# A change to a kernel

A Trainium2 kernel in raw Bass. Each change is traced through the code before it is run; then its result is given, and at the end why.

## The inputs

From the reference program:

~~~python
D_MODEL = 1024
BATCH = 1
SEQ = 256
DEPTH = 2
GRID_W = 64
CTX_LEN = 256
HEAD_DIM = 64
A_HEADS = 4
A_VDIM = 2 * HEAD_DIM
A_WIDTH = A_HEADS * A_VDIM
B_HEADS = 8
B_KV_HEADS = 2
B_REP = B_HEADS // B_KV_HEADS
B_WIDTH = B_HEADS * HEAD_DIM
A_Q_COLS = A_HEADS * 2 * HEAD_DIM
A_K_COLS = A_HEADS * 2 * HEAD_DIM
A_V_COLS = A_WIDTH
B_Q_COLS = B_HEADS * HEAD_DIM
B_K_COLS = B_KV_HEADS * HEAD_DIM
B_V_COLS = B_KV_HEADS * HEAD_DIM
IN_COLS = A_Q_COLS + A_K_COLS + A_V_COLS + B_Q_COLS + B_K_COLS + B_V_COLS
IN_SPLITS = (A_Q_COLS,
             A_Q_COLS + A_K_COLS,
             A_Q_COLS + A_K_COLS + A_V_COLS,
             A_Q_COLS + A_K_COLS + A_V_COLS + B_Q_COLS,
             A_Q_COLS + A_K_COLS + A_V_COLS + B_Q_COLS + B_K_COLS)
MIX_WIDTH = A_WIDTH + B_WIDTH
CONV_WIDTH = 3
MLP_HIDDEN = 4 * D_MODEL
ROPE_THETA = 10000.0
ROPE_FREQS = HEAD_DIM // 4
Q_BLOCK = 128
N_EVEN = (DEPTH + 1) // 2
N_ODD = DEPTH // 2
N_MOD = 6
EPS = 1e-6
DEPTH_2 = 1
def setup_inputs(seed=0):
    out = dict(first_inputs(seed))
    for name, value in second_inputs(seed + 1).items():
        if name != "x":
            out[name + "_2"] = value
    return out
def setup_inputs(seed=0):
    import zlib
    import numpy as np
    out = dict(_drawn_inputs(seed))
    spreads = {}
    factors = {'diff_lambda': 8.0,
     'diff_subln_g': 8.0,
     'q_norm_g': 8.0,
     'k_norm_g': 8.0,
     'conv_b': 8.0,
     'moba_q_gain_2': 5.832,
     'moba_k_gain_2': 4.59,
     'ffn_norm_g_2': 8.0,
     'peer_w_q_2': 3.982,
     'peer_sub_keys_2': 3.956,
     'peer_u_2': 4.364,
     'peer_v_2': 3.966}
    for name, (base, spread) in spreads.items():
        noise = np.random.default_rng([zlib.crc32(name.encode()), seed]).standard_normal(out[name].shape)
        drawn = base * np.exp(spread * noise) if base else spread * noise
        out[name] = __import__('jax').numpy.asarray(drawn.astype(out[name].dtype))
    for name, factor in factors.items():
        out[name] = (out[name] * factor).astype(out[name].dtype)
    return out
~~~

## The kernel

This version passes the check below. Parts that the changes do not touch are left out, as marked.

~~~python
from contextlib import ExitStack, contextmanager
import numpy as np
import concourse.bass as bass
from concourse import mybir
F32 = mybir.dt.float32
F32R = mybir.dt.float32r
U32 = mybir.dt.uint32
ALU = mybir.AluOpType
ACT = mybir.ActivationFunctionType
AX_X = mybir.AxisListType.X
P = 128
T = 256
D = 1024
KC = D // P
# ... lines 15 to 18 left out
LAM_INIT = 0.2
EPS = 1e-6
HEAD = 64
SCALE = HEAD ** -0.5
N_EXP = 128
TOPK = 16
# ... lines 25 to 31 stand in the diff
          ("conv_in", 24), ("conv_out", 8), ("mlp1", 64), ("in2_qk", 16), ("in2_v", 12), ("in2_gates", 24),
          ("ret_out", 8), ("moba_out", 4), ("out2", 8), ("peer_q", 16), ("peer_keys", 2),
          ("peer_u", N_EXP), ("peer_v", N_EXP)]
FIRST_UNIT = {}
N_UNITS = 0
for _name, _n in STAGES:
    FIRST_UNIT[_name] = N_UNITS
    N_UNITS += _n
SPLIT_STAGES = ("mlp0", "conv_in", "mlp1", "in2_qk", "in2_v", "in2_gates", "peer_q", "peer_u", "peer_v")
# ... lines 41 to 50 left out
CONST = {}
N_CONST = 0
for _name, _n in (("ident", P), ("mean_d", P), ("mean_64", P), ("mean_128", P), ("rot_2d", P), ("rot_1d", P),
                  ("iota", P), ("iota16", TOPK), ("cos_2d", T), ("sin_2d", T), ("cos_1d", T), ("sin_1d", T)):
    CONST[_name] = N_CONST
    N_CONST += _n
# ... lines 57 to 62 stand in the diff
    def add(self, k=1):
        self.n += k
        return self.now()
    def now(self):
        return self.n if self.i is None else self.i * self.per + self.n
@contextmanager
def rolled(eng, trips, counts):
    was = {c: c.n for c, _ in counts}
    with eng.Fori(0, trips) as i:
        for c, per in counts:
            c.i, c.per = i, per
        yield i
        for c, per in counts:
            assert c.n - was[c] == per, (c.n, was[c], per)
    for c, per in counts:
        c.i, c.n = None, was[c] + per * trips
def build(nc, stream, x_t, ctx_t, params, consts, decay, lam_in, rel_bias, onehot, dist_mask, bias_rows, out):
    with ExitStack() as ctx:
        at = {}
        def sb(name, shape, dt=F32):
# ... lines 83 to 90 stand in the diff
        ring_hi = sb("ring_hi", [P, RING, UNIT], F32R)
        arena = sb("arena", [P, N_EXP * T])
        late = sb("late", [P, 4096])
        resid = sb("resid", [P, KC, T])
        h = sb("h", [P, KC, T])
        par = sb("par", [P, N_PARAM])
        cst = sb("cst", [P, N_CONST])
# ... lines 98 to 107 stand in the diff
        def const(name, n=P):
            return cst[:, CONST[name]:CONST[name] + n]
        def area(at, *shape):
            size = int(np.prod(shape))
            a = arena[:, at:at + size]
            if len(shape) == 2:
                a = a.rearrange("p (a b) -> p a b", b=shape[1])
            if len(shape) == 3:
                a = a.rearrange("p (a b c) -> p a b c", b=shape[1], c=shape[2])
# ... lines 117 to 129 left out
        h_hi_3 = late_r[:, :].rearrange("p (a b) -> p a b", a=KC)
# ... lines 131 to 159 left out
        act_e = area(0, N_EXP, T)
        QUARTER = 3 * N_EXP * T // 4
        sco = area(QUARTER, 2, 16, P)
        cand = area(QUARTER + 4096, 8, TOPK * TOPK)
        hot = area(QUARTER + 6144, P, TOPK)
        mod_row = late[:, 2048:3072].rearrange("p (b n) -> p b n", b=2)
        bias = late[:, 0:2048].rearrange("p (h k) -> p h k", h=8)
        rowbuf = late[:, 3072:3072 + DIST]
        relb = late[:, 3456:3464]
        lamb = late[:, 3464:3720].rearrange("p (a n) -> p a n", a=4)
# ... lines 170 to 180 stand in the diff
        best_v = late[:, 3584:3712].rearrange("p (h k) -> p h k", h=8)
        best_u = late[:, 3712:3840].bitcast(U32)
# ... lines 183 to 189 stand in the diff
        sc1p = small[:, 104:120].rearrange("p (k c) -> p k c", c=2)
        gs, bs = small[:, 120:128], small[:, 128:136]
# ... lines 192 to 197 stand in the diff
        units_begun = sem("units_begun")
        full = [sem(f"full{b}") for b in range(8)]
        emptied = [sem(f"emptied{b}") for b in range(8)]
        params_in = sem("params_in")
        inputs = sem("inputs")
        bias_in = sem("bias_in")
# ... lines 204 to 228 left out
        lam_sum = sem("lam_sum")
        mod_cols = sem("mod_cols")
        row_ready = sem("row_ready")
        row_out = sem("row_out")
        dec_in = sem("dec_in")
        block1_done = sem("block1_done")
# ... lines 235 to 248 stand in the diff
            return value if i is None else i * per + value
        def unit_hi(act, u, i=None):
            s = u % RING
            act.wait_ge(landed[s], at_trip(i, 16 * TRIP // RING, 16 * (u // RING + 1)))
            act.activation(ring_hi[:, s, :], ring[:, s, :], ACT.Copy).then_inc(hi_ready, 1)
        def unit_lo(eng, u, i=None):
            s = u % RING
            eng.wait_ge(hi_ready, at_trip(i, TRIP, SPLIT_NO[u]))
            eng.tensor_tensor(ring_lo[:, s, :], ring[:, s, :], ring_hi[:, s, :],
                              ALU.subtract).then_inc(lo_ready[s], 1)
        block = ctx.enter_context(nc.Block())
        @block.tensor
        def _(pe):
            fills = [Count() for _ in range(8)]
            n_h, n_h_lo = Count(), Count()
            n_centred, n_squared, n_summed = Count(), Count(), Count()
            def start_fill(b):
                if fills[b].i is not None:
                    assert fills[b].n > 0
                if fills[b].n:
                    pe.wait_ge(emptied[b], fills[b].now())
# ... lines 270 to 278 left out
            def k_tile(u, rhs, bank, i=None):
                w = unit(u, i)
                start_fill(bank)
                for kc in range(KC):
                    r = rhs(kc)
                    n = r.shape[-1]
# ... lines 285 to 287 left out
                m.then_inc(full[bank], 1)
                fills[bank].add()
            def h_tile(u, h_hi, bank, i=None, first=False):
                w_hi, w_lo = split_unit(u, i)
                start_fill(bank)
                for w, x in ((w_hi, h_hi), (w_hi, h_lo), (w_lo, h_hi)):
                    if first and x is h_lo:
                        pe.wait_ge(h_lo_ready, n_h_lo.now())
                    if w is w_lo:
                        wait_unit_lo(u, i)
                    for kc in range(KC):
                        begin = w is w_hi and x is h_hi and kc == 0
                        m = pe.matmul(ps[:, bank, 0:T], w[:, kc * P:(kc + 1) * P], x[:, kc, :], start=begin,
                                      stop=w is w_lo and kc == KC - 1)
                        if begin:
                            m.then_inc(units_begun, 1)
                m.then_inc(full[bank], 1)
                fills[bank].add()
            def ones_sum(name, src, bank, n):
# ... lines 307 to 310 left out
                m.then_inc(full[bank], 1)
                fills[bank].add()
            def one(bank, lhs, rhs, shape):
                start_fill(bank)
                pe.matmul(shape, lhs, rhs, start=True, stop=True).then_inc(full[bank], 1)
                fills[bank].add()
            def wait_h():
                pe.wait_ge(h_dve, n_h.add())
                pe.wait_ge(h_act, n_h.now())
# ... lines 320 to 324 left out
            def ada_rows(u, i=None, between=None):
                for g in range(2):
# ... lines 327 to 335 left out
                    m.then_inc(full[4 + g], 1)
# ... lines 337 to 339 left out
                for g in range(2):
                    pe.wait_ge(emptied[4 + g], fills[4 + g].now())
# ... lines 342 to 345 left out
                    m.then_inc(full[6 + g], 1)
# ... lines 347 to 350 left out
            def ada_units(m):
# ... lines 352 to 361 left out
                if m % 2 == 1:
                    t.then_inc(full[7], 1)
                    fills[7].add()
            def ada_columns():
                pe.wait_ge(emptied[7], fills[7].now())
# ... lines 367 to 369 left out
                t.then_inc(full[7], 1)
# ... lines 371 to 376 left out
            def projections(src, wide):
# ... lines 378 to 396 left out
                m.then_inc(full[6], 1)
                fills[6].add()
            def v_units(u, n_units, lhs, n_tok):
                for tt in range(n_tok):
                    start_fill(tt)
                for k4 in range(4):
                    w = unit(u + k4)
                    for k2 in range(2):
                        kc = 2 * k4 + k2
                        for tt in range(n_tok):
# ... lines 407 to 410 left out
                            elif kc == KC - 1:
                                m.then_inc(full[tt], 1)
                for tt in range(n_tok):
                    fills[tt].add()
            def h_v_units(u, h_hi):
                for tt in range(2):
                    start_fill(tt)
                for k4 in range(4):
                    w_hi, w_lo = split_unit(u + k4)
                    for w, x in ((w_hi, h_hi), (w_hi, h_lo), (w_lo, h_hi)):
                        if w is w_lo:
                            wait_unit_lo(u + k4)
                        for k2 in range(2):
                            kc = 2 * k4 + k2
                            for tt in range(2):
# ... lines 426 to 431 left out
                                elif w is w_lo and kc == KC - 1:
                                    m.then_inc(full[tt], 1)
# ... lines 434 to 436 left out
            def attention(n_maps, scores, keys_of, at_t, values, between=None):
                for m in range(n_maps + 1):
# ... lines 439 to 442 left out
                    if m >= 1:
# ... lines 444 to 449 left out
                        t.then_inc(full[b], 1)
                        fills[b].add()
                        if k % 2 == 1:
                            pe.wait_ge(emptied[4], fills[4].now())
                            pe.wait_ge(emptied[5], fills[5].now())
# ... lines 455 to 457 left out
            pe.wait_ge(emptied[4], fills[4].now())
            pe.wait_ge(emptied[5], fills[5].now())
# ... lines 460 to 480 left out
            def values_a(hd):
# ... lines 482 to 486 left out
                m.then_inc(full[b], 1)
# ... lines 488 to 495 left out
            def values_b(hd):
# ... lines 497 to 503 left out
                if g == 1:
                    m.then_inc(full[b], 1)
# ... lines 506 to 522 left out
            def mean_half(half, bank, src, ready, count):
# ... lines 524 to 528 left out
                if half == 1:
                    m.then_inc(full[bank], 1)
# ... lines 531 to 539 left out
            def rows_in(u, i, w_hi, w_lo, x_hi, x_lo, x_lo_ready, x_no, first, last):
                for w, x in ((w_hi, x_hi), (w_lo, x_hi), (w_hi, x_lo)):
# ... lines 542 to 546 left out
                    for n in range(KC):
# ... lines 548 to 551 left out
                        elif end and n % 2 == 1:
                            m.then_inc(full[n // 2], 1)
# ... lines 554 to 606 left out
            pe.wait_ge(emptied[4], fills[4].now())
            pe.wait_ge(emptied[5], fills[5].now())
# ... lines 609 to 621 left out
            for hd in range(9):
                if hd < 8:
# ... lines 624 to 627 left out
                    pe.matmul(ps[:, b, T:T + P], zz[r, 4 + hd // 2, P:T], zz[r, hd // 2, P:T],
                              start=True, stop=True).then_inc(full[b], 1)
                    fills[b].add()
                if hd >= 1:
# ... lines 632 to 637 left out
                    pe.matmul(ps[:, b, P:T], rv[:, 1, k * P:(k + 1) * P], sdec[:, k % 2, T:T + P], start=False,
                              stop=True, skip_group_check=True).then_inc(full[b], 1)
# ... lines 640 to 656 left out
            def values_m(hd):
# ... lines 658 to 661 left out
                r = slice(HEAD * g, HEAD * (g + 1))
# ... lines 663 to 666 left out
                if g == 1:
                    m.then_inc(full[b], 1)
# ... lines 669 to 674 left out
            for n in range(4):
                w = unit(FIRST_UNIT["moba_out"] + n)
                for half in range(2):
# ... lines 678 to 684 left out
                    m.then_inc(full[b], 1)
                    fills[b].add()
            mark["moba_out"] = (fills[4].n, fills[5].n)
# ... lines 688 to 691 left out
            with rolled(pe, 2, [(fills[4], 4), (fills[5], 4)]) as i:
                for n in range(8):
                    h_tile(FIRST_UNIT["peer_q"] + n, h_hi_3, 4 + n % 2, i, n == 0)
            pe.wait_ge(emptied[4], fills[4].now())
            pe.wait_ge(emptied[5], fills[5].now())
            for un in range(2):
                w = unit(FIRST_UNIT["peer_keys"] + un)
                for tt in range(2):
                    for g4 in range(2):
                        b = 2 * tt + g4
                        start_fill(b)
                        for q in range(4):
                            hc = 8 * un + 4 * g4 + q
                            m = pe.matmul(ps[:, b, q * P:(q + 1) * P], qp[:, hc, tt * P:(tt + 1) * P],
                                          w[:, (hc % 8) * P:(hc % 8 + 1) * P], start=True, stop=True)
                            if tt == 0 and g4 == 0 and q == 0:
# ... lines 708 to 718 stand in the diff
                for tt in range(2):
# ... lines 720 to 743 stand in the diff
                        m.then_inc(units_begun, 1)
                wait_unit_lo(u, i)
                for n in range(KC):
                    m = pe.matmul(ps[:, n, 0:T], w_lo[:, n * P:(n + 1) * P], e_hi[:, e % 4, :], start=False,
# ... lines 748 to 755 stand in the diff
            with rolled(pe, N_EXP // 8 - 2, []) as i:
                for e in range(8):
                    expert_rows(8 + e, i)
            for e in range(N_EXP - 8, N_EXP):
                expert_rows(e, last=e == N_EXP - 1)
        @block.scalar
        def _(act):
            drains = {4: Count(), 5: Count()}
            steps = Count()
            act.dma_start(par[:, :], params).then_inc(params_in, 16)
            for dst, src in ((relb[0:32, :], rel_bias), (oneh[0:32, :], onehot), (dmask[0:8, :], dist_mask),
                             (lamb, lam_in), (cst[:, :], consts), (resid[:, :, :], x_t), (z, ctx_t)):
                act.dma_start(dst, src).then_inc(inputs, 16)
# ... lines 769 to 774 left out
            act.dma_start(bias_rows, rowbuf[0:8, :].unsqueeze(1).broadcast_to([8, P, DIST])).then_inc(row_out, 16)
            def drain(b, dst, func=ACT.Copy, n=T, **kw):
                act.wait_ge(full[b], drains[b].add())
                act.activation(dst, ps[:, b, 0:n], func, **kw).then_inc(emptied[b], 1)
            with rolled(act, EARLY_ADA // 8, [(drains[4], 1), (drains[5], 1)]):
                for g in range(2):
                    act.wait_ge(full[4 + g], drains[4 + g].add())
                    act.activation(mod_row[0:2, g, :], ps[0:2, 4 + g, :], ACT.Copy).then_inc(emptied[4 + g], 1)
            act.wait_ge(row_out, 16)
            toeplitz = bass.AP(bias_rows.tensor, bias_rows.offset + P - 1, [[DIST - 1, P], [P * DIST, 8], [1, T]])
            act.dma_start(bias, toeplitz).then_inc(bias_in, 16)
            n_norm, n_var, n_act_step = Count(), Count(), Count()
# ... lines 787 to 793 left out
            for kc in range(KC):
                m = act.activation(hcat[:, kc, 0:T], z[:, kc, :], ACT.Identity, scale=sc1p[:, kc, 1:2],
# ... lines 796 to 801 left out
            act.wait_ge(emptied[4], drains[4].now())
# ... lines 803 to 806 left out
            def attention(n_maps, exp_of, evac_of, between=None):
                for m in range(n_maps + 1):
# ... lines 809 to 813 left out
                    if m >= 1:
                        k = m - 1
                        b = 4 + k % 2
                        act.wait_ge(full[b], drains[b].add())
# ... lines 818 to 827 left out
            def evac_ab(k, b):
                hd, qt = divmod(k, 2)
                act.activation(attn_t[:, hd % 2, :, qt * P:(qt + 1) * P],
                               ps[:, b, :].rearrange("p (a b) -> p a b", a=4), ACT.Copy).then_inc(emptied[b], 1)
# ... lines 832 to 836 left out
            for n in range(KC):
                drain(4 + n % 2, branch[:, n, :], ACT.Identity, scale=mod[0][:, G1 + n, 0:1])
# ... lines 839 to 847 left out
            def half_h(scale, bias_, h_hi):
# ... lines 849 to 854 left out
                act.activation(h_hi[:, 4:8, :], h[:, 4:8, :], ACT.Copy).then_inc(h_act, 1)
            def mlp(l):
                u0 = FIRST_UNIT[f"mlp{l}"]
                def hidden(j):
                    b = 4 + j % 2
                    act.wait_ge(full[b], drains[b].add())
                    act.activation(hid[:, j % 2, :], ps[:, b, 0:T], ACT.Relu).then_inc(emptied[b], 1)
                    act.wait_ge(emptied[b], drains[b].now())
                    act.activation(hid2[:, j % 2, :], hid[:, j % 2, :], ACT.Square).then_inc(hid_ready, 1)
                with rolled(act, HID_TILES // 4, [(drains[4], 2), (drains[5], 2)]) as i:
# ... lines 865 to 871 left out
            def split_and_drain(stage, n, dst, func=ACT.Copy, i=None, ahead=True):
                if ahead:
                    unit_hi(act, FIRST_UNIT[stage] + n + 2, i)
                drain(4 + n % 2, dst, func)
# ... lines 876 to 881 left out
            with rolled(act, 2, [(drains[4], 4), (drains[5], 4)]) as i:
                for n in range(8):
                    split_and_drain("conv_in", n, conv_z[:, i * 8 + n, :], i=i)
            for n in range(16, 24):
                split_and_drain("conv_in", n, conv_z[:, n, :], ahead=n < 22)
            for n in range(KC):
                drain(4 + n % 2, branch[:, n, :], ACT.Identity, scale=mod[1][:, G1 + n, 0:1])
# ... lines 889 to 899 left out
            with rolled(act, 2, [(drains[4], 4), (drains[5], 4)]) as i:
                for n in range(8):
                    split_and_drain("in2_qk", n, zz[:, i * 8 + n, :], i=i)
            act.wait_ge(emptied[5], drains[5].now())
# ... lines 904 to 907 left out
            def gate_drain(n, func=ACT.Copy, bank=None):
                if n < 22:
                    unit_hi(act, FIRST_UNIT["in2_gates"] + n + 2)
# ... lines 911 to 933 left out
            def evac_m(k, b):
                hd, qt = divmod(k, 2)
                nt = qt + 1
                act.activation(m_attn_t[:, hd % 2, 0:nt, qt * P:(qt + 1) * P],
                               ps[:, b, 0:nt * P].rearrange("p (a b) -> p a b", a=nt), ACT.Copy).then_inc(emptied[b], 1)
            attention(16, exp_m, evac_m, lambda m: gate_drain(16 + m // 2, bank=4) if m % 2 == 0 and m < 16 else None)
            for n in range(KC):
                drain(4 + n % 2, y_a[:, n, :])
                if n in (1, 3):
                    c = slice(24 + 4 * (n - 1), 32 + 4 * (n - 1))
# ... lines 944 to 950 left out
            roots(T)
            half_h(param("ffn_g", 0, 8), None, h_hi_3)
            with rolled(act, 1, [(drains[4], 4), (drains[5], 4)]) as i:
                for n in range(8):
                    split_and_drain("peer_q", n, qp[:, i * 8 + n, :], i=i)
# ... lines 956 to 985 stand in the diff
                    expert_hi(8 + e, i, i * 8 + 8 + e)
            for half in range(2):
                c = slice(4 * half, 4 * half + 4)
                act.wait_ge(final, half + 1)
                act.dma_start(out[:, c, :], resid[:, c, :]).then_inc(stored, 16)
            act.wait_ge(stored, 32)
        @block.vector
        def _(dve):
            steps = Count()
            reads = {b: Count() for b in (0, 1, 2, 3, 6, 7)}
            def step(ins):
                ins.then_inc(dve_step, 1)
                steps.add()
            def settle():
                dve.wait_ge(dve_step, steps.now())
            def filled(b):
                dve.wait_ge(full[b], reads[b].add())
            def spread(a, n):
                return a.unsqueeze(1).broadcast_to([P, n, a.shape[-1]])
            n_rstd = Count()
# ... lines 1006 to 1010 left out
            filled(7)
# ... lines 1012 to 1015 left out
            dve.sem_inc(emptied[7], 1)
# ... lines 1017 to 1019 left out
            step(dve.tensor_tensor(nlam, lam2[:, 1:2], lam2[:, 0:1], ALU.subtract))
            settle()
            step(dve.tensor_scalar(nlam, nlam, -LAM_INIT, None, ALU.add))
            def mod_columns(l, bank, at):
                filled(bank)
                dve.tensor_tensor(mod[l][:, bass.ds(at, 4), :], ps[:, bank, 0:8].rearrange("p (a b) -> p a b", b=2),
                                  par[:, bass.ds(PARAM[f"ada_b{l}"] + at, 4)].unsqueeze(2).broadcast_to([P, 4, 2]),
                                  ALU.add).then_inc(emptied[bank], 1)
            with rolled(dve, EARLY_ADA // 8, [(reads[6], 1), (reads[7], 1)]) as i:
                for g in range(2):
                    mod_columns(0, 6 + g, i * 8 + 4 * g)
            def late_columns(row):
                at = EARLY_ADA + 4 * row
                mod_columns(at // ADA_UNITS, 7, at % ADA_UNITS)
# ... lines 1034 to 1036 left out
            dve.wait_ge(emptied[7], reads[7].now())
# ... lines 1038 to 1059 left out
            def variance(b, n=512):
# ... lines 1061 to 1064 left out
                dve.sem_inc(emptied[b], 1)
# ... lines 1066 to 1085 left out
            def norm_bqk(f, inverse):
                dst, g = normed_b[f]
# ... lines 1088 to 1091 left out
            dve.sem_inc(roped, 1)
# ... lines 1093 to 1095 left out
            dve.sem_inc(qk_ready, 1)
# ... lines 1097 to 1119 left out
            def norm_a(m):
                c = 2 * (m % 2)
                dve.wait_ge(exp_ready, n_exp.add(2))
                for i in range(2):
                    dve.sem_inc(emptied[c + i], 1)
# ... lines 1125 to 1141 left out
            def norm_b(m):
                c = m % 4
                dve.wait_ge(exp_ready, n_exp.add())
                dve.sem_inc(emptied[c], 1)
# ... lines 1146 to 1157 left out
            dve.wait_ge(emptied[6], reads[6].n)
            dve.sem_inc(o_ready, 1)
# ... lines 1160 to 1167 left out
            dve.sem_inc(mix_ready, 1)
            late_row()
            late_columns(2 * (ADA_UNITS // 4) - EARLY_ADA // 4 - 1)
            def wait_branch(name):
                dve.wait_ge(emptied[4], mark[name][0])
                dve.wait_ge(emptied[5], mark[name][1])
            def fold(ln, md, sc, sh):
                g, b = param("ln_g", 8 * ln, 8), param("ln_b", 8 * ln, 8)
                dve.wait_ge(h_act, n_hact.now())
# ... lines 1177 to 1184 left out
            def half_h(scale, bias_, h_hi):
# ... lines 1186 to 1197 left out
                dve.tensor_tensor(h_lo[:, 4:8, :], h[:, 4:8, :], h_hi[:, 4:8, :],
                                  ALU.subtract).then_inc(h_lo_ready, 1)
            def centre():
                filled(6)
                for c in (slice(0, 4), slice(4, 8)):
                    dve.tensor_tensor(zc[:, c, :], z[:, c, :], spread(ps[:, 6, 0:T], 4),
                                      ALU.subtract).then_inc(centred, 1)
            n_cent, n_hact, n_h_own = Count(), Count(), Count()
            n_hact.add()
            def layer_norm(to_h):
                centre()
                dve.wait_ge(centred, n_cent.add(2))
                dve.sem_inc(emptied[6], 1)
# ... lines 1211 to 1224 left out
            def mixer_norm(l, name):
                fold(2 * l, l, SC2, SH2)
                for half in range(2):
                    for b in (4, 5):
                        dve.wait_ge(emptied[b], mark[name][b - 4] - 2 * (1 - half))
# ... lines 1230 to 1234 left out
            def mlp_norm(l):
# ... lines 1236 to 1250 left out
                dve.sem_inc(emptied[1], 1)
                dve.sem_inc(emptied[3], 1)
                layer_norm(l == 0)
            n_hid = Count()
            def split_hidden(u0):
                def hidden(j):
                    dve.wait_ge(hid_ready, n_hid.add())
                    dve.tensor_copy(hid_hi[:, j % 2, :], hid2[:, j % 2, :]).then_inc(hid_hi_ready, 1)
                    dve.wait_ge(hid_hi_ready, n_hid.now())
                    dve.tensor_tensor(hid_lo[:, j % 2, :], hid2[:, j % 2, :], hid_hi[:, j % 2, :],
                                      ALU.subtract).then_inc(hid_lo_ready, 1)
# ... lines 1262 to 1274 left out
            dve.wait_ge(emptied[4], mark["conv_gb"][0] - 4)
            dve.wait_ge(emptied[5], mark["conv_gb"][1] - 4)
# ... lines 1277 to 1304 left out
            for v in range(3):
                for tt in range(2):
                    dst = rv[:, tt, 512 * v:512 * (v + 1)] if v < 2 else mv[:, tt, :]
                    filled(tt)
                    dve.tensor_copy(dst, ps[:, tt, :]).then_inc(emptied[tt], 1)
            flat_z = zz.rearrange("p a b -> p (a b)")
            def norm_mqk(f, inverse):
                dst = flat_z[:, 2048 + 512 * f:2048 + 512 * (f + 1)]
# ... lines 1313 to 1317 left out
            dve.sem_inc(qk_ready, 1)
# ... lines 1319 to 1323 left out
            for hd in range(8):
# ... lines 1325 to 1328 left out
                dve.sem_inc(emptied[b], 1)
# ... lines 1330 to 1332 left out
            dve.wait_ge(emptied[7], reads[7].n)
            dve.sem_inc(o_ready, 1)
            flat_r, flat_c = ret.rearrange("p a b -> p (a b)"), zc.rearrange("p a b -> p (a b)")
            for f in range(4):
                filled(6 + f % 2)
                c = slice(512 * f, 512 * (f + 1))
                dve.tensor_tensor(flat_c[:, c], flat_r[:, c], ps[:, 6 + f % 2, :], ALU.subtract).then_inc(
                    emptied[6 + f % 2], 1)
            dve.wait_ge(emptied[7], reads[7].n)
            dve.sem_inc(centred, 1)
            n_cent.add()
            wait_branch("gates")
# ... lines 1345 to 1352 left out
            dve.sem_inc(mix_ready, 1)
            dve.wait_ge(bias_in, 16)
            def max_m(m):
# ... lines 1356 to 1360 left out
                dve.wait_ge(emptied[m % 4], reads[m % 4].n)
# ... lines 1362 to 1371 left out
            def values_m(hd):
# ... lines 1373 to 1375 left out
                filled(6 + jt % 2)
# ... lines 1377 to 1379 left out
            dve.wait_ge(emptied[7], reads[7].n)
            dve.sem_inc(mix_ready, 1)
# ... lines 1382 to 1387 left out
            for half in range(2):
                for b in (4, 5):
                    dve.wait_ge(emptied[b], mark["out2"][b - 4] - 2 * (1 - half))
                c = slice(4 * half, 4 * half + 4)
                dve.tensor_tensor(resid[:, c, :], resid[:, c, :], branch[:, c, :], ALU.add).then_inc(block1_done, 1)
            rms_norm("ffn_g", h_hi_3)
            for un in range(2):
                for tt in range(2):
                    for g4 in range(2):
                        b = 2 * tt + g4
                        filled(b)
# ... lines 1399 to 1401 left out
            for b in range(4):
                dve.wait_ge(emptied[b], reads[b].n)
# ... lines 1404 to 1419 left out
            v16 = top_v.rearrange("p h c k -> p (h c) k")
            i16 = top_i.rearrange("p h c k -> p (h c) k")
            bu = best_u.rearrange("p (h k) -> p h k", h=8)
            hot4 = hot.rearrange("p (h k) a -> p h k a", h=8)
            cand4 = cand.rearrange("p h (a b) -> p h a b", a=TOPK)
# ... lines 1425 to 1433 stand in the diff
                    step(dve.tensor_scalar(pick_u, best_u, by, None, op))
                    settle()
                    step(dve.tensor_copy(pick, pick_u))
                    settle()
# ... lines 1438 to 1445 stand in the diff
                gates = found[tt][:, 2, :].rearrange("p (h k) -> p h k", h=8)
                step(dve.tensor_tensor(gates, best_v, best_v[:, :, 0:1].broadcast_to([P, 8, TOPK]), ALU.subtract))
            settle()
            dve.sem_inc(topk_done, 1)
            for tt in range(2):
                gates = found[tt][:, 2, :].rearrange("p (h k) -> p h k", h=8)
                dve.wait_ge(gate_exp, 2 + tt + 1)
                step(dve.tensor_reduce(exps, gates, AX_X, ALU.add))
                settle()
                step(dve.reciprocal(exps, exps))
                settle()
# ... lines 1457 to 1501 stand in the diff
                    expert_lo(8 + e, i, i * 8 + 8 + e)
            for half in range(2):
                c = slice(4 * half, 4 * half + 4)
                for b in range(4 * half, 4 * half + 4):
                    if b in (4, 5):
                        dve.wait_ge(full[b], mark["experts"][b - 4])
                    else:
                        filled(b)
# ... lines 1510 to 1513 left out
        def _(pool):
            def units_lo(stage, trips, which=range(TRIP)):
                with pool.Fori(0, trips) as i:
                    for n in which:
                        unit_lo(pool, FIRST_UNIT[stage] + n, i)
            odd = range(1, TRIP, 2)
            unit_lo(pool, FIRST_UNIT["mlp0"])
            units_lo("mlp0", 8, odd)
            units_lo("conv_in", 3)
            unit_lo(pool, FIRST_UNIT["mlp1"])
            units_lo("mlp1", 8, odd)
            units_lo("in2_qk", 6)
            for n in range(20, 24):
# ... lines 1527 to 1543 stand in the diff
            def load(v, s):
                sp.dma_start(ring[:, s, :], stream[v]).then_inc(landed[s], 16)
            for s in range(RING):
                load(s, s)
            with sp.Fori(1, N_UNITS // RING) as r:
                for s in range(RING):
# ... lines 1550 to 1554 left out
def _constants():
    c = np.zeros((P, N_CONST), np.float32)
    def put(name, a):
        c[:, CONST[name]:CONST[name] + a.shape[1]] = a
    put("ident", np.eye(P))
    put("mean_d", np.full((P, P), 1.0 / D))
    put("mean_64", np.kron(np.eye(2), np.full((HEAD, HEAD), 1.0 / HEAD)))
    put("mean_128", np.full((P, P), 1.0 / P))
    f = np.arange(HEAD)
    def rotation(half):
        r = np.zeros((HEAD, HEAD))
        first = f % (2 * half) < half
        r[f[first], f[first] + half] = -1.0
        r[f[~first], f[~first] - half] = 1.0
# ... lines 1569 to 1571 left out
    put("iota", np.tile(np.arange(P), (P, 1)))
    put("iota16", np.tile(np.arange(TOPK), (P, 1)))
# ... lines 1574 to 1578 left out
    put("cos_2d", np.tile(np.cos(ang), (2, 1)))
# ... lines 1580 to 1583 left out
    put("cos_1d", np.tile(np.cos(ang), (2, 1)))
# ... lines 1585 to 1643 left out
def kernel(**inputs):
# ... lines 1645 to 1649 left out
    at = 0
# ... lines 1651 to 1671 left out
~~~

## The check

Each version is built for the chip and then run in the instruction-level simulator with its race detector on. The run must end, and the outputs must be finite and agree with the reference within bounds. A version can fail by a data race, a semaphore race, a deadlock, NaN or inf, wrong values, a read of memory that it has not written, or a refusal by the build. The simulator fills memory that was never written with NaN and refuses most reads of bytes that still belong to an earlier tile. The race detector takes semaphore waits and drains, with what follows from them, as order. Queue order serves between TensorE's matmuls and transposes, except in the row-tile case below; on another engine it does not order a compute instruction's write after an earlier compute instruction's read, whatever the distance. It also counts as data races, when nothing orders them, two engines on one PSUM bank and 32-partition quadrant, reads included; two matmuls from different row tiles of one tiling mode into one bank and quadrant; and two Pool instructions in which different Q7 cores both read or both write the same 16 partitions, the cores being counted from each operand's start partition. A wait on an engine's compute instruction covers its earlier compute instructions. Most reads of SBUF or PSUM bytes last written under another tensor's name are refused, padding included.

## Change 1, to the kernel above

~~~diff
--- before.py
+++ after.py
@@ -25,7 +25,10 @@
 HID_TILES = 4 * D // P
 MASKED = -1e30
 TAKEN = -3.0e38
-POOL_TOKENS = (2, 2, 2, 2)
+FIRST_GATED = 44
+GROUPS = T // 4
+HOT_BANKS = 3
+GATED_UNITS = N_EXP - FIRST_GATED
 ADA_UNITS = 48
 EARLY_ADA = 40
 STAGES = [("ada0", EARLY_ADA), ("attn_in", 18), ("ada_late", 2 * ADA_UNITS - EARLY_ADA), ("attn_out", 8), ("mlp0", 64),
@@ -57,6 +60,10 @@
 DIST = 384
 DEC = 384
 SH1, SC1, G1, SH2, SC2, G2 = range(0, 48, 8)
+def groups_before(k):
+    return range(-(-4 * k // 5), min(GROUPS, -(-4 * (k + 1) // 5)))
+def tokens_gated(k):
+    return 4 * min(GROUPS, -(-4 * (k + 1) // 5))
 class Count:
     def __init__(self):
         self.n, self.i, self.per = 0, None, 0
@@ -83,8 +90,8 @@
             t = ctx.enter_context(nc.sbuf_tensor(name, shape, dt))
             at[name] = nc.sbuf_base - 4 * int(np.prod(shape[1:]))
             return t
-        def rounded(name, like, shape):
-            return nc.alloc_sbuf_tensor_at(name, shape, F32R, offset=at[like])
+        def rounded(name, like, shape, skip=0):
+            return nc.alloc_sbuf_tensor_at(name, shape, F32R, offset=at[like] + 4 * skip)
         def sem(name):
             return ctx.enter_context(nc.semaphore(name))
         ring = sb("ring", [P, RING, UNIT])
@@ -98,10 +105,17 @@
         mod = [sb(f"mod{l}", [P, 48, 2]) for l in range(2)]
         cact = sb("cact", [P, KC, 2])
         small = sb("small", [P, 160])
+        gate_hi = sb("gate_hi", [P, T])
+        gate_lo = sb("gate_lo", [P, T])
         ring_lo = rounded("ring_lo", "ring", [P, RING, UNIT])
         arena_r = rounded("arena_r", "arena", [P, 21504])
         late_r = rounded("late_r", "late", [P, 2048])
         h_lo = rounded("h_lo", "h", [P, KC, T])
+        gate_r = rounded("gate_r", "gate_lo", [P, T])
+        e_pair = rounded("e_pair", "late", [P, 4, 2 * T], 2048)
+        hot1_hi = [rounded("hot1_hi_a", "late", [P, 4, P], 2048), rounded("hot1_hi_b", "cst", [P, 4, P], CONST["cos_2d"])]
+        hot1_lo = [rounded("hot1_lo_a", "late", [P, 4, P], 2560), rounded("hot1_lo_b", "cst", [P, 4, P], CONST["cos_1d"])]
+        hot2 = [rounded("hot2_a", "late", [P, 4, P], 3072), rounded("hot2_b", "cst", [P, 4, P], CONST["mean_64"])]
         def param(name, k=0, n=1):
             a = PARAM[name] + k
             return par[:, a:a + n]
@@ -170,11 +184,8 @@
         lamw = late[:, 3720:3848].rearrange("p (a n) -> p a n", a=2)
         dmask = late[:, 2048:2048 + DIST]
         oneh = late[:, 2432:2432 + DIST]
-        e_pair = late_r[:, :].rearrange("p (s n) -> p s n", s=4)
         e_hi, e_lo = e_pair[:, :, 0:T], e_pair[:, :, T:2 * T]
-        i1_t, i2_t, gate_t = late[:, 0:256], late[:, 256:512], late[:, 512:768]
-        hot1 = late[:, 768:2816].rearrange("p (b t n) -> p b t n", b=4, t=4)
-        hot2 = h[:, :, :].rearrange("p a (c n) -> p (a c) n", n=P).rearrange("p (b t) n -> p b t n", b=4)
+        i1_t, i2_t = late[:, 3584:3840], late[:, 3840:4096]
         top_v = late[:, 2816:3072].rearrange("p (h c k) -> p h c k", h=8, c=2)
         top_i = late[:, 3072:3328].rearrange("p (h c k) -> p h c k", h=8, c=2)
         top_iu = late[:, 3328:3584].bitcast(U32).rearrange("p (h k) -> p h k", h=16)
@@ -183,7 +194,6 @@
         pick_u = late[:, 3840:3968].bitcast(U32)
         pick = late[:, 3968:4096]
         found = [cst[:, CONST["cos_2d"] + 384 * i:CONST["cos_2d"] + 384 * (i + 1)].rearrange("p (a n) -> p a n", a=3) for i in range(2)]
-        i2_now = cst[:, CONST["cos_2d"] + 768:CONST["cos_2d"] + 784].rearrange("p (b t) -> p b t", b=4)
         nmax, sums, inv = small[:, 0:32], small[:, 32:64], small[:, 64:96]
         lam2, nlam, gsub = small[:, 96:98], small[:, 98:99], small[:, 99:100]
         mqg = small[:, 100:101]
@@ -192,6 +202,7 @@
         ga_, ba_ = small[:, 136:144], small[:, 144:152]
         exps = small[:, 152:160]
         ps = ctx.enter_context(nc.psum_tensor("ps", [P, 8, 512], F32))
+        iota_ps = ps[:, 3, 0:P]
         landed = [sem(f"landed{s}") for s in range(RING)]
         hi_ready = sem("hi_ready")
         lo_ready = [sem(f"lo_ready{s}") for s in range(RING)]
@@ -235,14 +246,11 @@
         sdec_ready = sem("sdec_ready")
         topk_done = sem("topk_done")
         half_found = sem("half_found")
-        hot1_ready = sem("hot1_ready")
-        hot2_ready = sem("hot2_ready")
-        plain_ready = sem("plain_ready")
-        gated = sem("gated")
+        iota_ready = sem("iota_ready")
+        hot_ready = sem("hot_ready")
+        unit_gated = sem("unit_gated")
         final = sem("final")
         stored = sem("stored")
-        pool_step = sem("pool_step")
-        i2_copied = sem("i2_copied")
         gate_exp = sem("gate_exp")
         mark = {}
         def at_trip(i, per, value):
@@ -708,11 +716,13 @@
                                 m.then_inc(units_begun, 1)
                         m.then_inc(full[b], 1)
                         fills[b].add()
-            with rolled(pe, N_EXP // 8, [(fills[4], 4), (fills[5], 4)]) as i:
+            def peer_u_tile(n, i=None):
+                h_tile(FIRST_UNIT["peer_u"] + n, h_hi_3, 4 + n % 2, i)
+            with rolled(pe, FIRST_GATED // 8, [(fills[4], 4), (fills[5], 4)]) as i:
                 for n in range(8):
-                    h_tile(FIRST_UNIT["peer_u"] + n, h_hi_3, 4 + n % 2, i)
-            mark["peer_u"] = (fills[4].n, fills[5].n)
-            mark["hot"] = [fills[b].n for b in range(4)]
+                    peer_u_tile(n, i)
+            for n in range(FIRST_GATED // 8 * 8, FIRST_GATED - 2):
+                peer_u_tile(n)
             pe.wait_ge(half_found, 2)
             for a in range(3):
                 start_fill(6 + a % 2)
@@ -720,24 +730,34 @@
                     m = pe.transpose(ps[:, 6 + a % 2, tt * P:(tt + 1) * P], found[tt][:, a, :], const("ident"))
                 m.then_inc(full[6 + a % 2], 1)
                 fills[6 + a % 2].add()
-            n_hot = Count()
-            with rolled(pe, T // 16, [(fills[b], 1) for b in range(4)] + [(n_hot, 4)]) as i:
-                for b in range(4):
-                    pe.wait_ge(hot1_ready, n_hot.add())
-                    pe.wait_ge(hot2_ready, n_hot.now())
-                    start_fill(b)
-                    for t in range(4):
-                        m = pe.matmul(ps[:, b, t * P:(t + 1) * P], hot1[:, b, t, :], hot2[:, b, t, :],
-                                      start=True, stop=True)
-                    m.then_inc(full[b], 1)
-                    fills[b].add()
-            pe.wait_ge(gated, 1)
+            for n in range(FIRST_GATED - 2, FIRST_GATED):
+                peer_u_tile(n)
+            mark["ungated"] = (fills[4].n, fills[5].n)
+            def token_gates(g):
+                b = g % HOT_BANKS
+                pe.wait_ge(hot_ready, g + 1)
+                start_fill(b)
+                for t in range(4):
+                    pe.matmul(ps[:, b, t * P:(t + 1) * P], hot1_hi[g % 2][:, t, :], hot2[g % 2][:, t, :],
+                              start=True, stop=False)
+                    m = pe.matmul(ps[:, b, t * P:(t + 1) * P], hot1_lo[g % 2][:, t, :], hot2[g % 2][:, t, :],
+                                  start=False, stop=True)
+                m.then_inc(full[b], 1)
+                fills[b].add()
+            for k in range(GATED_UNITS):
+                for g in groups_before(k):
+                    token_gates(g)
+                peer_u_tile(FIRST_GATED + k)
             def expert_rows(e, i=None, first=False, last=False):
                 u = FIRST_UNIT["peer_v"] + e
                 w_hi, w_lo = split_unit(u, i)
                 pe.wait_ge(e_hi_ready, at_trip(i, TRIP, e + 1))
                 pe.wait_ge(e_lo_ready, at_trip(i, TRIP, e + 1))
                 for n in range(KC):
+                    if first:
+                        if n == 6:
+                            pe.wait_ge(unit_gated, GATED_UNITS)
+                        start_fill(n)
                     m = pe.matmul(ps[:, n, :], w_hi[:, n * P:(n + 1) * P], e_pair[:, e % 4, :], start=first,
                                   stop=False, skip_group_check=True)
                     if n == 0:
@@ -748,8 +768,6 @@
                                   stop=last, skip_group_check=True)
                     if last:
                         m.then_inc(full[n], 1)
-            for b in range(8):
-                start_fill(b)
             mark["experts"] = (fills[4].n + 1, fills[5].n + 1)
             for e in range(8):
                 expert_rows(e, first=e == 0)
@@ -956,30 +974,35 @@
             for n in range(8, 16):
                 split_and_drain("peer_q", n, qp[:, n, :], ahead=n < 14)
             first_hi("peer_u")
-            with rolled(act, 12, [(drains[4], 4), (drains[5], 4)]) as i:
+            with rolled(act, FIRST_GATED // 8, [(drains[4], 4), (drains[5], 4)]) as i:
                 for n in range(8):
                     split_and_drain("peer_u", n, act_e[:, i * 8 + n, :], ACT.Gelu, i=i)
             act.wait_ge(topk_done, 1)
             for tt in range(2):
                 act.activation(found[tt][:, 2, :], found[tt][:, 2, :], ACT.Exp).then_inc(gate_exp, 1)
-            with rolled(act, 4, [(drains[4], 4), (drains[5], 4)]) as i:
-                for n in range(8):
-                    split_and_drain("peer_u", 96 + n, act_e[:, i * 8 + 96 + n, :], ACT.Gelu, i=i)
-            unit_hi(act, FIRST_UNIT["peer_v"] + 2)
-            act.wait_ge(topk_done, 2)
-            with act.Fori(0, T // 16) as i:
-                for b in range(4):
-                    act.wait_ge(plain_ready, i * 4 + (b + 1))
-                    for t in range(4):
-                        m = act.activation(hot1[:, b, t, :], hot1[:, b, t, :], ACT.Copy,
-                                           scale=gate_t[:, bass.ds(i * 16 + 4 * b + t, 1)])
-                    m.then_inc(hot1_ready, 1)
-            act.wait_ge(gated, 1)
+            for n in range(FIRST_GATED // 8 * 8, FIRST_GATED):
+                split_and_drain("peer_u", n, act_e[:, n, :], ACT.Gelu)
             def expert_hi(e, i=None, row=None):
                 if e >= 3:
                     unit_hi(act, FIRST_UNIT["peer_v"] + e, i)
                 act.activation(e_hi[:, e % 4, :], act_e[:, e if row is None else row, :], ACT.Copy).then_inc(e_hi_ready, 1)
-            for e in range(8):
+            for k in range(GATED_UNITS):
+                n = FIRST_GATED + k
+                b = 4 + n % 2
+                t = tokens_gated(k)
+                unit_hi(act, FIRST_UNIT["peer_u"] + n + 2)
+                act.wait_ge(full[b], drains[b].add())
+                if k >= 2:
+                    act.wait_ge(unit_gated, k - 1)
+                m = act.activation(ps[:, 6 + k % 2, 0:t], ps[:, b, 0:t], ACT.Gelu)
+                if t < T:
+                    m = act.activation(act_e[:, n, t:T], ps[:, b, t:T], ACT.Gelu)
+                m.then_inc(emptied[b], 1)
+                if k >= GATED_UNITS - 3:
+                    expert_hi(k - (GATED_UNITS - 3))
+            unit_hi(act, FIRST_UNIT["peer_v"] + 2)
+            act.wait_ge(unit_gated, GATED_UNITS)
+            for e in range(3, 8):
                 expert_hi(e)
             with rolled(act, N_EXP // 8 - 1, []) as i:
                 for e in range(8):
@@ -1425,9 +1448,8 @@
             for tt in range(2):
                 top16(lambda r: v16[:, r, :], lambda r: top_iu[:, r, :], lambda r: sco[:, tt, r, :], 16)
                 step(dve.tensor_copy(i16, top_iu))
-                for hd in range(8):
-                    step(dve.tensor_tensor(cand4[:, hd], top_v[:, hd, 0, :].unsqueeze(2).broadcast_to([P, TOPK, TOPK]),
-                                           top_v[:, hd, 1, :].unsqueeze(1).broadcast_to([P, TOPK, TOPK]), ALU.add))
+                step(dve.tensor_tensor(cand4, top_v[:, :, 0, :].unsqueeze(3).broadcast_to([P, 8, TOPK, TOPK]),
+                                       top_v[:, :, 1, :].unsqueeze(2).broadcast_to([P, 8, TOPK, TOPK]), ALU.add))
                 settle()
                 top16(lambda r: best_v[:, r, :], lambda r: bu[:, r, :], lambda r: cand[:, r, :], 8)
                 for c, (op, by) in enumerate(((ALU.logical_shift_right, 4), (ALU.bitwise_and, 15))):
@@ -1438,8 +1460,8 @@
                     step(dve.tensor_tensor(hot, pick.unsqueeze(2).broadcast_to([P, P, TOPK]),
                                            spread(const("iota16", TOPK), P), ALU.is_equal))
                     settle()
-                    for hd in range(8):
-                        step(dve.tensor_tensor(hot4[:, hd], hot4[:, hd], spread(top_i[:, hd, c, :], TOPK), ALU.mult))
+                    step(dve.tensor_tensor(hot4, hot4, top_i[:, :, c, :].unsqueeze(2).broadcast_to([P, 8, TOPK, TOPK]),
+                                           ALU.mult))
                     settle()
                     step(dve.tensor_reduce(found[tt][:, c, :], hot, AX_X, ALU.add))
                     settle()
@@ -1457,45 +1479,64 @@
                 dve.tensor_tensor(gates, gates, exps.unsqueeze(2).broadcast_to([P, 8, TOPK]),
                                   ALU.mult).then_inc(half_found, 1)
                 dve.wait_ge(half_found, tt + 1)
-            for a, dst in enumerate((i1_t, i2_t, gate_t)):
-                filled(6 + a % 2)
-                m = dve.tensor_copy(dst, ps[:, 6 + a % 2, 0:T])
-                m.then_inc(emptied[6 + a % 2], 1)
-            for b in (6, 7):
-                dve.wait_ge(emptied[b], reads[b].n)
-            dve.sem_inc(topk_done, 1)
-            def one_hots(b, t0):
-                k = POOL_TOKENS[b]
-                dve.tensor_tensor(hot2[:, b, k:4, :], spread(const("iota"), 4 - k),
-                                  i2_t[:, bass.ds(t0 + k, 4 - k)].unsqueeze(2).broadcast_to([P, 4 - k, P]), ALU.is_equal)
-                dve.tensor_tensor(hot1[:, b], spread(const("iota"), 4),
-                                  i1_t[:, bass.ds(t0, 4)].unsqueeze(2).broadcast_to([P, 4, P]),
-                                  ALU.is_equal).then_inc(plain_ready, 1)
-            def gate(b, t0):
+            for a, dst in enumerate((i1_t, i2_t)):
+                filled(6 + a)
+                dve.tensor_copy(dst, ps[:, 6 + a, 0:T]).then_inc(emptied[6 + a], 1)
+            filled(6)
+            step(dve.tensor_copy(gate_r[:, :], ps[:, 6, 0:T]))
+            settle()
+            step(dve.tensor_copy(gate_hi[:, :], gate_r[:, :]))
+            settle()
+            dve.tensor_tensor(gate_lo[:, :], ps[:, 6, 0:T], gate_hi[:, :], ALU.subtract).then_inc(emptied[6], 1)
+            dve.wait_ge(emptied[7], reads[7].n)
+            dve.tensor_copy(iota_ps, const("iota")).then_inc(iota_ready, 1)
+            dve.wait_ge(iota_ready, 1)
+            dve.wait_ge(emptied[6], reads[6].n)
+            def one_hots(g):
+                for t in range(4):
+                    c = slice(4 * g + t, 4 * g + t + 1)
+                    dve.tensor_scalar(hot2[g % 2][:, t, :], iota_ps, i2_t[:, c], None, ALU.is_equal)
+                    dve.tensor_scalar(hot1_hi[g % 2][:, t, :], iota_ps, i1_t[:, c], gate_hi[:, c], ALU.is_equal, ALU.mult)
+                    m = dve.tensor_scalar(hot1_lo[g % 2][:, t, :], iota_ps, i1_t[:, c], gate_lo[:, c], ALU.is_equal,
+                                          ALU.mult)
+                m.then_inc(hot_ready, 1)
+            def gate_tokens(g, units):
+                b = g % HOT_BANKS
                 filled(b)
-                a = act_e[:, :, bass.ds(t0, 4)]
-                dve.tensor_tensor(a, a, ps[:, b, :].rearrange("p (t e) -> p e t", t=4), ALU.mult).then_inc(emptied[b], 1)
-            dve.wait_ge(emptied[4], mark["peer_u"][0])
-            dve.wait_ge(emptied[5], mark["peer_u"][1])
-            for b in range(3):
-                one_hots(b, 4 * b)
-            with rolled(dve, T // 16 - 1, [(reads[b], 1) for b in range(4)]) as i:
-                for b in range(4):
-                    one_hots((b + 3) % 4, i * 16 + 4 * (b + 3))
-                    gate(b, i * 16 + 4 * b)
-            one_hots(3, T - 4)
-            for b in range(4):
-                gate(b, T - 16 + 4 * b)
-            for b in range(4):
-                dve.wait_ge(emptied[b], reads[b].n)
-            dve.sem_inc(gated, 1)
+                gates = ps[:, b, :].rearrange("p (t e) -> p e t", t=4)
+                a = act_e[:, :, 4 * g:4 * g + 4]
+                dve.tensor_tensor(a[:, 0:units], a[:, 0:units], gates[:, 0:units], ALU.mult)
+                dve.tensor_copy(a[:, units:N_EXP], gates[:, units:N_EXP]).then_inc(emptied[b], 1)
+            n_u = [Count(), Count()]
+            n_u[0].n, n_u[1].n = mark["ungated"]
+            def gate_unit(k):
+                n = FIRST_GATED + k
+                t = tokens_gated(k)
+                dve.wait_ge(emptied[4 + n % 2], n_u[n % 2].add())
+                if t < T or k == GROUPS * 5 // 4:
+                    last_group = t // 4 - 1
+                    dve.wait_ge(emptied[last_group % HOT_BANKS], reads[last_group % HOT_BANKS].n)
+                dve.tensor_tensor(act_e[:, n, 0:t], ps[:, 6 + k % 2, 0:t], act_e[:, n, 0:t],
+                                  ALU.mult).then_inc(unit_gated, 1)
+            for g in range(2):
+                one_hots(g)
+            for b in (4, 5):
+                dve.wait_ge(emptied[b], n_u[b - 4].n)
             def expert_lo(e, i=None, row=None):
                 dve.wait_ge(e_hi_ready, at_trip(i, TRIP, e + 1))
                 dve.tensor_tensor(e_lo[:, e % 4, :], act_e[:, e if row is None else row, :], e_hi[:, e % 4, :],
                                   ALU.subtract).then_inc(e_lo_ready, 1)
                 if e % 2 == 0:
                     unit_lo(dve, FIRST_UNIT["peer_v"] + e, i)
-            for e in range(8):
+            for k in range(GATED_UNITS):
+                for g in groups_before(k):
+                    gate_tokens(g, FIRST_GATED + k)
+                    if g + 2 < GROUPS:
+                        one_hots(g + 2)
+                gate_unit(k)
+                if k >= GATED_UNITS - 3:
+                    expert_lo(k - (GATED_UNITS - 3))
+            for e in range(3, 8):
                 expert_lo(e)
             with rolled(dve, N_EXP // 8 - 1, []) as i:
                 for e in range(8):
@@ -1527,17 +1568,6 @@
                 unit_lo(pool, FIRST_UNIT["in2_gates"] + n)
             units_lo("peer_q", 2)
             units_lo("peer_u", 16)
-            pool.wait_ge(topk_done, 2)
-            with pool.Fori(0, T // 16) as i:
-                for b in range(4):
-                    pool.wait_ge(full[b], i + mark["hot"][b])
-                    pool.tensor_copy(i2_now[:, b, :], i2_t[:, bass.ds(i * 16 + 4 * b, 4)]).then_inc(pool_step, 1)
-                    pool.wait_ge(pool_step, i * 4 + (1 + b))
-                    pool.sem_inc(i2_copied, 1)
-                    for t in range(POOL_TOKENS[b]):
-                        m = pool.tensor_scalar(hot2[:, b, t, :], const("iota"), i2_now[:, b, t:t + 1], None,
-                                               ALU.is_equal)
-                    m.then_inc(hot2_ready, 1)
             units_lo("peer_v", 16, odd)
         @block.sync
         def _(sp):
~~~

### Trace

1. Hunks, in order.
- Constants: `FIRST_GATED = 44`, `GROUPS = 64`, `HOT_BANKS = 3`, `GATED_UNITS = 84`; helpers `groups_before`, `tokens_gated`.
- Buffers: new `gate_hi`, `gate_lo`; F32R aliases `gate_r`, `e_pair`, `hot1_hi`, `hot1_lo`, `hot2` over `late`, `cst`, `gate_lo`; `i1_t`, `i2_t` move to late 3584..4095; `i2_now` goes.
- PSUM: `iota_ps` in bank 3.
- Semaphores: `iota_ready`, `hot_ready`, `unit_gated` replace seven others.
- TensorE: 42 units, the transposes, units 42 and 43, then 84 units interleaved with 64 token groups on banks 0..2; `start_fill` moves into `expert_rows`.
- ScalarE: units 44..127 write banks 6 and 7 for gated tokens and `act_e` for the rest; experts 0..2 are rounded early.
- VectorE: 4-D top-k operands, gate split, one-hots from `iota_ps`, `gate_tokens`, `gate_unit`.
- Pool: the one-hot block goes, with its waits on `topk_done` and `full[0..3]`.

2. Schedule by hand. `groups_before`: k=0 gives range(0,1); k=1 gives 1; k=3 gives 3; k=4 gives range(4,4), empty; k=5 gives 4. k=40 gives range(32,33). At the end, k=77 is range(62,63); k=78 is range(63,64), since -(-312//5)=63 and -(-316//5)=64; k=79 and later are empty. All 64 groups are covered once, and TensorE and VectorE use the same helper.
`tokens_gated`: k=0 gives 4, k=4 gives 16, k=77 gives 252, k=78 gives 256, and so do all later k.

3. Is the hot buffer pair rewritten while TensorE reads it? `one_hots(g + 2)` comes after `gate_tokens(g)`, whose `filled(b)` waits for the last matmul of group g. Closed. TensorE in turn has `pe.wait_ge(hot_ready, g + 1)`, and bank g%3 is guarded by `start_fill(b)`.

4. Do the aliases destroy live bytes? hot1_hi_a is late 2048..2559, hot1_lo_a 2560..3071, hot2_a 3072..3583. These cover `top_v` and `top_i`, whose last uses precede a `settle()`. hot1_hi_b and hot1_lo_b cover both `found` tiles; the transposes that read them have been awaited by `filled(6)`, `filled(7)`, `filled(6)`. hot2_b covers mean_64 to rot_1d and stops before `iota`. Each alias is written under its own name before TensorE reads it. `gate_lo` overwrites `gate_r` only after the copy to `gate_hi` and `settle()`.

5. Are the matmul groups sound within a bank? For each t a `start=True` hi product is followed at once by its lo product. The next t clears the bank's bits, but the earlier columns are finished. The Trainium skill's PSUM page says that only bits are cleared, never data, so the sums stay.

6. Can ScalarE write bank 6 or 7 while it is in use? For k=0 the wait on `full[4]` follows `token_gates(0)`, which needs `hot_ready` 1, and VectorE reaches that after `dve.wait_ge(emptied[6], reads[6].n)`. For k>=2, `act.wait_ge(unit_gated, k - 1)` means gate_unit(k-2) is done. In `expert_rows`, banks 6 and 7 wait for `unit_gated` 84. Bank 3's iota reads ended before `hot_ready` 64, which TensorE awaited.

7. Who writes `act_e[:, n, 0:t]` before `gate_unit(k)` reads it? The group copies: `dve.tensor_copy(a[:, units:N_EXP], gates[:, units:N_EXP])`, with units = 44 + k, put raw gates into rows n and above for tokens 4g..4g+3. Both are VectorE instructions, and the Trainium skill's VectorE page says that queue order and the pipeline drain do not make a same-engine read after a write safe; here a wait or an explicit drain is needed. The guard is:
`if t < T or k == GROUPS * 5 // 4:` then a wait on `emptied[last_group % HOT_BANKS]`.
First trip: k=0, t=4, last group 0, a wait on `emptied[0]` for the copy. k=1: t=8, group 1, bank 1. Middle: k=40, t=132, group 32, bank 2. k=77: t=252, group 62, bank 2. All are guarded.

8. Does the guard fire for the last group? `GROUPS * 5 // 4` is 80. At k=78, t=256, so `t < T` is false, and 78 is not 80: no wait. Yet k=78 is the trip that runs `gate_tokens(63, 122)`, whose copy writes rows 122..127 at tokens 252..255. The next work is `gate_unit(78)`, with n=122, reading `act_e[:, 122, 0:256]`, which holds row 122's four tokens just copied. It also writes the same bytes.

9. Could something between them order the two? `one_hots(65)` is skipped by `g + 2 < GROUPS`. The other wait is `dve.wait_ge(emptied[4 + n % 2], ...)`, bank 4, raised by ScalarE after unit 122. That ScalarE instruction waited for `full[4]` of unit 122 and `unit_gated` 77, which is gate_unit(76). TensorE's unit 122 follows `token_gates(63)`, whose `start_fill(0)` needs only the emptying by group 60. None of these includes group 63's copy, which itself waits for that fill. The copy's increment of `emptied[0]` is first awaited at k=80, two units late.

10. Are there other trips of the same kind? gate_unit(79) reads row 123, also without its own wait, and its ScalarE wait reaches only `unit_gated` 78, which is gate_unit(77). So it too is unordered with the copy. From k=80 the guard fires.

11. Remaining places. Rounding experts early: at k=81 ScalarE has waited for `unit_gated` 80, so gate_unit(79) and all group multiplications before it are complete, and row 0 is final. e_pair slots 0..2 cover hot_a bytes; the group 62 matmuls are behind unit 125's `full`. Slot 3 covers `i1_t` and `i2_t` and is written only after `unit_gated` 84.

12. Is there a deadlock at the tail? expert_lo(0) at VectorE k=81 needs the hi part of peer_v unit 0, made by ScalarE at k=82 before its wait, and that wait is for `unit_gated` 81, already raised. expert_lo(2) needs peer_v unit 2's hi part, issued after ScalarE's loop; its k=83 wait is for 82, met. TensorE's early wait for `half_found` 2 needs top-k and `gate_exp`; ScalarE reaches the Exp after draining 40 units, and units 40 and 41 need from it banks it has emptied and hi parts it has already made. No cycle in the printed lines.

13. Operands: `tensor_scalar` has one PSUM tensor and SBUF pointer scalars; `gate_unit` has one PSUM and one SBUF tensor; PSUM writes are 4-byte. These are legal. Removing Pool's waits leaves none of its later reads uncovered: peer_v units are guarded inside `unit_lo`.

14. Weighing. Buffers, banks and counts hold, but the guard's second clause names trip 80 while the last group falls in trip 78. The read of row 122's tokens 252..255 right after their write lacks any semaphore on every schedule. Stale values there are the possible consequence, but the unordered pair itself should be reported first. The expected result is a data race on `act_e`.

Verdict before the run: it fails with a data race (chance of passing: 6 in 100).

### Result

The version failed with a data race.

~~~text
RaceCondition: Single-core race (core 0)
READ(arena) without proper synchronization with prior op WRITE(arena) which is DVE instruction #1979, but this READ is only synchronized with DVE instructions through #1976.
Prior Instruction I-12686 : DVE TensorCopy out=[dt.float32@arena_set+31484:[[32768, 128], [256, 6], [1, 4]]] in=[dt.float32@ps_set+122:[[4096, 128], [1, 6], [128, 4]]]  update:S[emptied0]++1
Current Instruction I-12688 : DVE TensorTensor wait:S[emptied4]>=190 out=[dt.float32@arena_set+31232:[[32768, 128], [1, 256]]] in=[dt.float32@ps_set+3072:[[4096, 128], [1, 256]], dt.float32@arena_set+31232:[[32768, 128], [1, 256]]] op=AluOpType.mult  update:S[unit_gated]++1
~~~

## Trying a fix

Step 8 found it: the guard's second clause names trip 80, but group 63 runs in trip 78. I-12686 is that group's copy, updating `emptied0`; I-12688 is `gate_unit(78)` on row 122 (31232 = 122 × 256), waiting only on `emptied4`. Every trip with a group needs the guard.

~~~diff
--- before.py
+++ after.py
@@ -1514,5 +1514,5 @@
                 t = tokens_gated(k)
                 dve.wait_ge(emptied[4 + n % 2], n_u[n % 2].add())
-                if t < T or k == GROUPS * 5 // 4:
+                if groups_before(k):
                     last_group = t // 4 - 1
                     dve.wait_ge(emptied[last_group % HOT_BANKS], reads[last_group % HOT_BANKS].n)
~~~

Trip 78 now waits for group 63's increment of `emptied[0]`, which also covers trips 79 to 83. Trips without a group, such as 4 and 80, lose their wait, but the trip before, or trip 78, already awaited the last copy. The count is `reads[0].n` after `filled(0)`, so no deadlock arises. The remaining risk is a hidden fault in the tail, where experts 0 to 2 start early, or wrong values. Chance of passing: 84 in 100.

The patched version passed the check.

The pass confirms that the wait in trip 78 removes the reported race, and no later fault shows in the simulator; the patched version was not run on a chip. It cures the fault with a real semaphore wait and gives up no part of the change. No other printed place needs mending.

## Why change 1 failed

The Trainium skill's VectorE page gives the rule: queue order and the drain do not make a same-engine read after a write safe. Before the change, VectorE waited for the last `emptied` count of banks 0 to 3 before `gated` rose and the experts began.

A chip lacks the guarantee too, but the failing version was not run on one. The copy is 24 elements per partition and the read meets the shared tokens last, so harm is unclear.

The trace in hindsight. Step 8 decided it, and steps 7 and 9 support it, with the rule for VectorE and the missing order through `emptied[4]`. Step 1 miscounts: the diff removes six semaphores (`hot1_ready`, `hot2_ready`, `plain_ready`, `gated`, `pool_step`, `i2_copied`), not seven. Step 10 ends with "From k=80 the guard fires", but since `t < T` is false there, it fires at trip 80 alone. Neither slip touches the verdict.

Step 10's second unordered read, `gate_unit(79)` on row 123, was not reported by the message. The patched version does not have it: the wait in trip 78 comes earlier on VectorE and covers the same copy. The doubts about aliases, banks and deadlock in steps 3 to 6 and 11 to 13 are settled for the simulator by the patched version, which differs from the failing one only in the condition of the wait.

To carry over. When a wait is made conditional on a trip number, work out from the loop's own ceiling arithmetic which trip issues the last producer, and check that a wait covering it runs before its first reader, whichever trip makes that wait. On VectorE, queue order alone does not order a read after a write of the same bytes; a semaphore wait or a drain must stand between them, or the order must follow from other waits.
